# Start-up state of the expert scatter pipeline: zeroing the transposed one-hot and the y halves on the compute engines, and the semaphore counts around it

A Trainium2 kernel in raw Bass, reviewed for correctness before it was run.

## The reference

~~~python
import math
import jax, jax.numpy as jnp
from jax import lax
import numpy as np
D_MODEL = 1024
BATCH = 1
SEQ = 256
DEPTH = 2
N_SELF = DEPTH // 2
N_CROSS = DEPTH - N_SELF
N_DENSE = (DEPTH + 1) // 2
N_MOE = DEPTH // 2
CONV_WIDTH = 3
N_HEADS = 16
HEAD_DIM = D_MODEL // N_HEADS
BLOCK_Q = 128
D_FF = 2816
D_FF_EXPERT = 2816
N_EXPERTS = 8
TOP_K = 2
RMS_EPS = 1e-6
kernel_name = "yoco_shortconv_stickbreaking_moe"
def rms_norm(x, g):
    xf = x.astype(jnp.float32)
    y = xf * lax.rsqrt(jnp.mean(xf * xf, axis=-1, keepdims=True) + RMS_EPS)
    return (y * g.astype(jnp.float32)).astype(x.dtype)
def swiglu(h, w_gu, w_down):
    gate, up = jnp.split(h @ w_gu, 2, axis=-1)
    return (jax.nn.silu(gate) * up) @ w_down
def short_conv_mixer(h, w_in, conv_w, w_out):
    c_gate, val, b_gate = jnp.split(h @ w_in, 3, axis=-1)
    u = c_gate * val
    conv = lax.conv_general_dilated(
        u, conv_w[:, None, :].astype(u.dtype), window_strides=(1,),
        padding=[(CONV_WIDTH - 1, 0)], dimension_numbers=('NWC', 'WIO', 'NWC'),
        feature_group_count=D_MODEL)
    return (b_gate * conv) @ w_out
def stick_breaking_attention(q, k, v):
    seq = q.shape[1]
    scale = 1.0 / math.sqrt(HEAD_DIM)
    outs = []
    for blk in range(seq // BLOCK_Q):
        t0 = blk * BLOCK_Q
        t1 = t0 + BLOCK_Q
        qb = q[:, t0:t1].astype(jnp.float32)
        kb = k[:, :t1].astype(jnp.float32)
        vb = v[:, :t1]
        z = jnp.einsum('bqhd,bshd->bhqs', qb, kb) * scale
        t_idx = t0 + jnp.arange(BLOCK_Q)[:, None]
        s_idx = jnp.arange(t1)[None, :]
        causal = s_idx < t_idx
        log_1m_beta = jnp.where(causal, jax.nn.log_sigmoid(-z), 0.0)
        suffix = lax.cumsum(log_1m_beta, axis=3, reverse=True) - log_1m_beta
        attn = jnp.where(causal, jnp.exp(jax.nn.log_sigmoid(z) + suffix), 0.0)
        outs.append(jnp.einsum('bhqs,bshd->bqhd', attn.astype(vb.dtype), vb))
    return jnp.concatenate(outs, axis=1)
def moe_swiglu(h, w_router, w_gu, w_down):
    logits = (h @ w_router).astype(jnp.float32)
    top_val, top_idx = lax.top_k(logits, TOP_K)
    top_w = jax.nn.softmax(top_val, axis=-1)
    gates = jnp.sum(jax.nn.one_hot(top_idx, N_EXPERTS, dtype=jnp.float32) * top_w[..., None], axis=1)
    y = jnp.zeros_like(h)
    for e in range(N_EXPERTS):
        y = y + gates[:, e:e + 1].astype(h.dtype) * swiglu(h, w_gu[e], w_down[e])
    return y
def setup_inputs(seed: int = 0) -> dict:
    key = jax.random.key(seed)
    ks = jax.random.split(key, 16)
    f32 = jnp.float32
    d = D_MODEL
    def nrm(k, shape, fan_in):
        return jax.random.normal(k, shape, f32) * (fan_in ** -0.5)
    def gain(k, shape):
        return 1.0 + 0.02 * jax.random.normal(k, shape, f32)
    return {
        "x": jax.random.normal(ks[0], (BATCH, SEQ, d), f32),
        "g_mix": gain(ks[1], (DEPTH, d)),
        "g_ffn": gain(ks[2], (DEPTH, d)),
        "g_final": gain(ks[3], (d,)),
        "a_w_in": nrm(ks[4], (N_SELF, d, 3 * d), d),
        "a_conv_w": nrm(ks[5], (N_SELF, CONV_WIDTH, d), CONV_WIDTH),
        "a_w_out": nrm(ks[6], (N_SELF, d, d), d),
        "g_kv": gain(ks[7], (d,)),
        "w_kv": nrm(ks[8], (d, 2 * d), d),
        "b_w_q": nrm(ks[9], (N_CROSS, d, d), d),
        "b_w_o": nrm(ks[10], (N_CROSS, d, d), d),
        "ffn_w_gu": nrm(ks[11], (N_DENSE, d, 2 * D_FF), d),
        "ffn_w_down": nrm(ks[12], (N_DENSE, D_FF, d), D_FF),
        "moe_w_router": nrm(ks[13], (N_MOE, d, N_EXPERTS), d),
        "moe_w_gu": nrm(ks[14], (N_MOE, N_EXPERTS, d, 2 * D_FF_EXPERT), d),
        "moe_w_down": nrm(ks[15], (N_MOE, N_EXPERTS, D_FF_EXPERT, d), D_FF_EXPERT),
    }
def reference(x, g_mix, g_ffn, g_final, a_w_in, a_conv_w, a_w_out, g_kv, w_kv,
              b_w_q, b_w_o, ffn_w_gu, ffn_w_down, moe_w_router, moe_w_gu, moe_w_down):
    bsz, seq, d = x.shape
    k_shared = None
    v_shared = None
    for i in range(DEPTH):
        if i < N_SELF:
            h = rms_norm(x, g_mix[i])
            x = x + short_conv_mixer(h, a_w_in[i], a_conv_w[i], a_w_out[i])
        else:
            if i == N_SELF:
                kv = rms_norm(x, g_kv) @ w_kv
                k_shared, v_shared = jnp.split(kv, 2, axis=-1)
                k_shared = k_shared.reshape(bsz, seq, N_HEADS, HEAD_DIM)
                v_shared = v_shared.reshape(bsz, seq, N_HEADS, HEAD_DIM)
            j = i - N_SELF
            h = rms_norm(x, g_mix[i])
            q = (h @ b_w_q[j]).reshape(bsz, seq, N_HEADS, HEAD_DIM)
            o = stick_breaking_attention(q, k_shared, v_shared).reshape(bsz, seq, d)
            x = x + o @ b_w_o[j]
        h = rms_norm(x, g_ffn[i])
        if i % 2 == 0:
            x = x + swiglu(h, ffn_w_gu[i // 2], ffn_w_down[i // 2])
        else:
            m = i // 2
            y = moe_swiglu(h.reshape(bsz * seq, d), moe_w_router[m], moe_w_gu[m], moe_w_down[m])
            x = x + y.reshape(bsz, seq, d)
    return rms_norm(x, g_final)
_drawn_inputs = setup_inputs
def setup_inputs(seed=0):
    import zlib
    import numpy as np
    out = dict(_drawn_inputs(seed))
    spreads = {}
    factors = {}
    for name, (base, spread) in spreads.items():
        noise = np.random.default_rng([zlib.crc32(name.encode()), seed]).standard_normal(out[name].shape)
        drawn = base * np.exp(spread * noise) if base else spread * noise
        out[name] = __import__('jax').numpy.asarray(drawn.astype(out[name].dtype))
    for name, factor in factors.items():
        out[name] = (out[name] * factor).astype(out[name].dtype)
    return out
~~~

## The kernel before

This version passed the check below.

Parts that the change does not touch are left out, as marked.

~~~python
from contextlib import ExitStack
import concourse.bass as bass
from concourse import mybir
F32 = mybir.dt.float32
F32R = mybir.dt.float32r
I32 = mybir.dt.int32
ALU = mybir.AluOpType
ACT = mybir.ActivationFunctionType
AX = mybir.AxisListType
P = 128
SEQ = 256
D = 1024
KT = D // P
TT = SEQ // P
F = 2816
FC = 256
STEPS = F // FC
NH = 16
HD = D // NH
NE = 8
EPS = 1e-6
UNIT = 2048
HALF = UNIT // 2
RAW = 11
SPLIT = 6
CONV = 3
MAX_ITEMS = NE + 3
U_WIN = 0
U_WOUT = U_WIN + 12
U_FFN = U_WOUT + 4
U_K = U_FFN + 3 * STEPS
U_V = U_K + 4
U_Q = U_V + 4
U_WO = U_Q + 4
U_MOE = U_WO + 4
ITEM_UNITS = 3 * STEPS
SLOTS_STATIC = {
# ... lines 38 to 45 left out
SLOTS_MOE = (5, 6, 0, 1, 2, 3, 4, 7, 8, 9, 10)
# ... lines 47 to 50 left out
def prev_on_slot(u):
    found = [v for v in range(u) if slot_of(v) == slot_of(u)]
    return found[-1] if found else None
def lin(reg, by, const):
    return const + by * reg if isinstance(reg, int) else reg * by + const
ITEM_ORDER = [("gu", 0, 0), ("gu", 0, 1)]
# ... lines 57 to 59 left out
ACT_FFN = TT * STEPS
HT_NORMS = 5 * 4
SCATTER_BANK = (2, 3, 0, 1)
def tile_after(n):
    kind, j, part = ITEM_ORDER[n]
    if kind == "gu" and part == 1:
        return j if j in (0, STEPS - 1) else None
    return j + 1 if kind == "down" and j < STEPS - 2 else None
def trunk(nc, x_in, g_mix, g_ffn, g_final, w_in, conv_w, w_out, g_kv, w_kv, w_q, w_o,
          ffn_gu, ffn_down, w_router, moe_gu, moe_down, out):
    with ExitStack() as ctx:
        def sb(name, shape, dt=F32):
            return ctx.enter_context(nc.sbuf_tensor(name, shape, dt))
        def sem(name):
            return ctx.enter_context(nc.semaphore(name))
# ... lines 75 to 82 left out
        mix_lo = sb("mix_lo", [P, UNIT], F32R)
        hTf = sb("hTf", [P, 2, 512])
        act_sb = sb("act_sb", [P, 2, FC])
        actT_hi = sb("actT_hi", [P, 2, FC], F32R)
        actT_lo = sb("actT_lo", [P, 2, FC], F32R)
        ident = sb("ident", [P, P])
        neg_upto = sb("neg_upto", [P, P], F32R)
        neg_all = sb("neg_all", [P, P], F32R)
# ... lines 91 to 94 left out
        onehot_r = sb("onehot_r", [P, TT, P], F32R)
        onehotT = sb("onehotT", [P, TT, P], F32R)
        vecT = sb("vecT", [P, 64])
        small = sb("small", [P, 480])
# ... lines 99 to 129 left out
        ATT = 7 * UNIT
# ... lines 131 to 140 left out
        l_lo = [hflat_lo[:, 768 * b:768 * (b + 1)].rearrange("p (h n) -> p h n", h=2) for b in range(2)]
        y_hi, y_lo = hflat_hi[:, D:2 * D], hflat_lo[:, D:2 * D]
        mixT_hi = mix_hi[:, :].rearrange("p (c n) -> p c n", c=KT)
        mixT_lo = mix_lo[:, :].rearrange("p (c n) -> p c n", c=KT)
        xs_hi = mix_hi[:, :].rearrange("p (a n) -> p a n", a=TT)
        xs_lo = mix_lo[:, :].rearrange("p (a n) -> p a n", a=TT)
        ps = ctx.enter_context(nc.psum_tensor("ps", [P, 8, 512], F32))
        GAIN = {"mix0": 0, "mix1": 8, "ffn0": 16, "ffn1": 24, "kv": 32}
        TAP = 40
# ... lines 150 to 170 left out
        logits_ps, nmax_done, expo_done, sel_done, pos_ps, tbl_done = (
            sem("logits_ps"), sem("nmax_done"), sem("expo_done"), sem("sel_done"), sem("pos_ps"), sem("tbl_done"))
        oneh_done, onehT_ps, onehT_done = sem("oneh_done"), sem("onehT_ps"), sem("onehT_done")
        yh_done, yl_done, sc_done, comb_done = sem("yh_done"), sem("yl_done"), sem("sc_done"), sem("comb_done")
        out_done, tap_done = sem("out_done"), sem("tap_done")
        def slot(s):
# ... lines 177 to 187 left out
        def _(sp):
            def load(u, src, reg=0, units=0):
                s = slot_of(u)
                prev = u - RAW if u >= U_MOE + RAW or units == ITEM_UNITS else prev_on_slot(u)
                if prev is not None:
                    sp.wait_ge(lo_done, lin(reg, 2 * units, 2 * prev + 2))
                if len(src.shape) == 4:
# ... lines 195 to 225 left out
                load(U_FFN + 5, gu_src(ffn_gu[0], r + 2, 0), r, 3)
                load(U_FFN + 6, gu_src(ffn_gu[0], r + 2, 1), r, 3)
                load(U_FFN + 7, rows_src(ffn_down[0], r + 1), r, 3)
            load(U_K - 1, rows_src(ffn_down[0], STEPS - 1))
            for k in range(4):
                load(U_K + k, cols_src(w_kv, 256 * k))
            for k in range(4):
                load(U_V + k, rows_src(w_kv[:, D:2 * D], k))
            for k in range(4):
                load(U_Q + k, cols_src(w_q[0], 256 * k))
            for k in range(4):
                load(U_WO + k, rows_src(w_o[0], k))
            def item(gu_w, down_w, i, order=ITEM_ORDER, first=False):
                for n, (kind, j, part) in enumerate(order):
                    if first and n < RAW and slot_of(U_MOE + n) == 7:
                        sp.wait_ge(ol_done, KT)
                    load(U_MOE + n, gu_src(gu_w, j, part) if kind == "gu" else rows_src(down_w, j),
                         0 if first else i, 0 if first else ITEM_UNITS)
            item(moe_gu[0, 0], moe_down[0, 0], 0, first=True)
            with sp.Fori(1, NE) as i:
                item(moe_gu[0][i], moe_down[0][i], i)
            sp.wait_ge(tbl_done, 1)
            items = sp.value_load(table_i[0:1, 0:1], min_val=NE, max_val=MAX_ITEMS)
            with sp.If(items > NE):
                with sp.Fori(NE, items) as i:
                    e = sp.value_load(table_i[0:1, bass.ds(i - (NE - 1), 1)], min_val=0, max_val=NE - 1)
                    item(moe_gu[0][e], moe_down[0][e], i)
            item(moe_gu[0, 0], moe_down[0, 0], items, order=ITEM_ORDER[:3])
            sp.dma_start(xn[:, 0, :], g_final.rearrange("(a n) -> a n", a=1).to_broadcast([P, D])).then_inc(gf_in, 16)
            for t in range(TT):
                sp.wait_ge(out_done, t + 1)
                sp.dma_start(out[0, t * P:(t + 1) * P, :], x[:, t]).then_inc(out_s, 16)
            sp.wait_ge(out_s, 16 * TT)
        @block.gpsimd
        def _(pool):
            pool.memset(ident[:, :], 0.0)
            pool.memset(ones[:, :], 1.0)
            pool.memset(conv_u[:, :, 0:2], 0.0)
            pool.memset(lower8, 1.0)
            pool.memset(hTf[:, 0, 0:P], -1.0)
            pool.memset(onehotT[:, :, :].bitcast(F32), 0.0)
            pool.memset(item_pos, -1.0)
            pool.memset(item_gate, 0.0)
            pool.iota(iota_i[:, :], pattern=[[1, P]], base=0, channel_multiplier=0)
            pool.drain()
            pool.affine_select(out=ident[:, :], in_=ident[:, :], compare_op=ALU.not_equal, fill=1.0,
                               base=0, pattern=[[-1, P]], channel_multiplier=1)
            pool.affine_select(out=before[:, :], in_=ones[:, :], compare_op=ALU.is_gt, fill=0.0,
                               base=0, pattern=[[1, P]], channel_multiplier=-1)
            pool.affine_select(out=lower8, in_=lower8, compare_op=ALU.is_gt, fill=0.0,
                               base=0, pattern=[[1, 8], [-1, 8]], channel_multiplier=0)
            pool.affine_select(out=hTf[:, 0, P:2 * P], in_=hTf[:, 0, 0:P], compare_op=ALU.is_ge, fill=0.0,
                               base=0, pattern=[[-1, P]], channel_multiplier=1)
            pool.tensor_copy(iota[:, :], iota_i[:, :])
            pool.drain()
            pool.tensor_copy(neg_all[:, :], hTf[:, 0, 0:P])
            pool.tensor_copy(neg_upto[:, :], hTf[:, 0, P:2 * P])
            pool.tensor_copy(keep[:, 0:P], before[:, :])
            pool.tensor_copy(keep[:, P:2 * P], ones[:, :])
            pool.tensor_copy(keep[:, 2 * P:3 * P], before[:, :])
            pool.drain()
            pool.tensor_scalar(drop, keep, -1.0, 1e30, ALU.add, ALU.mult)
            pool.drain()
            pool.memset(scr8[:, 0, 0:1], 0.0).then_inc(const_done, 1)
            for c in range(KT):
                pool.wait_ge(m_done, c + 1)
                pool.tensor_tensor(lpart[c % 2], lpart[c % 2], keep.unsqueeze(1).to_broadcast([P, 2, 384]),
                                   ALU.mult).then_inc(mk_done, 1)
        @block.scalar
        def _(act):
            def split(u, reg=0, units=0, loads=0):
                s = slot_of(u)
                act.wait_ge(raw_in[s], lin(reg, 32 * loads, landed(u)))
                for h in range(2):
                    at = 2 * u + h
                    if at >= SPLIT:
                        act.wait_ge(half_used, lin(reg, 2 * units, at - SPLIT + 1))
                    act.activation(whi[:, ring(at)], slot(s)[:, h * HALF:(h + 1) * HALF],
                                   ACT.Copy).then_inc(hi_done, 1)
            def root(n):
                act.wait_ge(var_done, n + 1)
                act.activation(std, var, ACT.Sqrt).then_inc(std_done, 1)
            def h_quarter(n, q, reg=0):
                act.wait_ge(hm_done, lin(reg, 2, n + 1))
                act.activation(hT_hi[:, q // 2, 4 * (q % 2):4 * (q % 2) + 4, :],
                               hTf[:, n % 2, :].rearrange("p (k n) -> p k n", k=4), ACT.Copy).then_inc(hh_done, 1)
            def silu(gate_up_unit, bank, buf, reg=0, units=0):
                act.wait_ge(half_used, lin(reg, 2 * units, 2 * gate_up_unit + 2))
                act.activation(act_sb[:, buf, :], ps[:, bank, 0:FC], ACT.Silu).then_inc(silu_done, 1)
            def act_high(n, bank, buf, reg=0, tiles=0):
                act.wait_ge(at_done, lin(reg, tiles, n + 1))
                act.activation(actT_hi[:, buf, :], ps[:, bank, 0:FC], ACT.Copy).then_inc(ah_done, 1)
            def copy_c(m, reg=0):
                act.wait_ge(half_used, lin(reg, 6, 6 * m + 2))
                if not (isinstance(reg, int) and m == 0):
                    act.wait_ge(conv_done, lin(reg, 1, m))
                act.activation(conv_c, ps[:, 4, :].rearrange("p (c n) -> p c n", c=2), ACT.Copy).then_inc(c_copied, 1)
            def conv_high(m, reg=0):
                act.wait_ge(conv_done, lin(reg, 1, m + 1))
                act.activation(mix_hi[:, bass.ds(lin(reg, 512, 512 * m), 512)], conv_a.rearrange("p c n -> p (c n)"),
                               ACT.Copy).then_inc(ch_done, 1)
            act.wait_ge(rw_in, 16)
            act.activation(rw_hi[:, :, :], rw[:, :, :], ACT.Copy).then_inc(rh_done, 1)
            root(0)
            split(U_WIN)
# ... lines 331 to 371 left out
            for q in range(4):
                h_quarter(8 + q, q)
            def copy_cols(u, n, bank, to, scale):
                act.wait_ge(half_used, 2 * u + 2)
                act.activation(to[:, 2 * n:2 * n + 2, :], ps[:, bank, :].rearrange("p (c n) -> p c n", c=2),
                               ACT.Copy, scale=scale).then_inc(kq_copied, 1)
            split(U_K + 3)
            copy_cols(U_K, 0, 4, kT, 1.0)
# ... lines 380 to 396 left out
            def first_part(c):
                act.wait_ge(z_done, c + 1)
                if c >= 2:
                    act.wait_ge(ll_done, c - 1)
                z = ps[:, 2 * (c % 3):2 * (c % 3) + 2, 0:384]
                act.activation(lpart[c % 2], z, ACT.Abs)
                act.drain()
                act.activation(lpart[c % 2], lpart[c % 2], ACT.Exp, scale=-1.0)
                act.drain()
                act.activation(lpart[c % 2], lpart[c % 2], ACT.Ln, bias=1.0).then_inc(l_done, 1)
            def out_high(c):
                act.wait_ge(o_done, c + 1)
                act.activation(mixT_hi[:, c, :], ps[:, 6 + c % 2, 0:SEQ], ACT.Copy).then_inc(oh_done, 1)
            first_part(0)
            for c in range(KT + 2):
                if c + 1 < KT:
                    first_part(c + 1)
                if c < KT:
                    act.wait_ge(mk_done, c + 1)
                    if c >= 2:
                        act.wait_ge(s_done, c - 1)
                    act.activation(l_hi[c % 2], lpart[c % 2], ACT.Copy).then_inc(lh_done, 1)
                if 1 <= c <= KT:
                    act.wait_ge(w_done, c)
                    act.activation(wpart[(c - 1) % 2], wpart[(c - 1) % 2], ACT.Exp).then_inc(p_done, 1)
                if c >= 2:
                    out_high(c - 2)
            split(U_WO + 3)
            split(U_MOE)
            split(U_MOE + 1)
            split(U_MOE + 2)
            root(3)
            for t in range(TT):
                act.wait_ge(xn_done, 2 * 3 + t + 1)
                act.activation(xs_hi[:, t], xn[:, t], ACT.Copy).then_inc(xs_hi_done, 1)
            for q in range(4):
                h_quarter(16 + q, q)
            act.wait_ge(nmax_done, 1)
            for t in range(TT):
                act.activation(expo[:, t], logits[:, t], ACT.Exp, bias=nmax[:, t:t + 1]).then_inc(expo_done, 1)
            for q in range(2):
                h_quarter(HT_NORMS + q, q)
            act.wait_ge(tbl_done, 1)
            items = act.value_load(table_i[0:1, 0:1], min_val=NE, max_val=MAX_ITEMS)
            with act.Fori(0, items) as i:
                for n in range(3, ITEM_UNITS + 3):
                    kind, j, part = ITEM_ORDER[n - 3]
                    if kind == "gu" and part == 1:
                        silu(U_MOE + n - 3, 4 + j % 2, j % 2, i, ITEM_UNITS)
                    if kind == "gu" and part == 1 and j == 1:
                        act.wait_ge(onehT_ps, i + 1)
                        act.activation(onehotT[:, :, :].rearrange("p a b -> p (a b)"), ps[:, 3, 0:2 * P],
                                       ACT.Copy).then_inc(onehT_done, 1)
                    if kind == "gu" and part == 1 and j == STEPS - 1:
                        for q in range(2):
                            h_quarter(HT_NORMS + 2 + q, q, i)
                    done = tile_after(n - 3)
                    if done is not None:
                        act_high(ACT_FFN + done, 6 + done % 2, done % 2, i, STEPS)
                    split(U_MOE + n, i, ITEM_UNITS, 3)
                for c in range(2):
                    act.wait_ge(half_used, i * (2 * ITEM_UNITS) + 2 * (U_MOE + ITEM_UNITS))
                    act.activation(y_hi[:, 512 * c:512 * (c + 1)], ps[:, c, :], ACT.Copy).then_inc(yh_done, 1)
            root(4)
        @block.vector
        def _(dve):
            def split(u, reg=0, units=0):
                s = slot_of(u)
                for h in range(2):
                    at = 2 * u + h
                    dve.wait_ge(hi_done, lin(reg, 2 * units, at + 1))
                    dve.tensor_tensor(wlo[:, ring(at)], slot(s)[:, h * HALF:(h + 1) * HALF], whi[:, ring(at)],
                                      ALU.subtract).then_inc(lo_done, 1)
            def mean_square(n, scratch):
                for t in range(TT):
                    dve.tensor_tensor_reduce(scratch[t], x[:, t], x[:, t], 1.0, 0.0, ALU.mult, ALU.add,
                                             ssq[:, t:t + 1])
                dve.drain()
                dve.tensor_scalar(var, ssq, 1.0 / D, EPS, ALU.mult, ALU.add).then_inc(var_done, 1)
            def normalise(n):
                dve.wait_ge(std_done, n + 1)
                dve.reciprocal(rstd, std)
                dve.drain()
                for t in range(TT):
                    dve.tensor_scalar(xn[:, t], x[:, t], rstd[:, t:t + 1], None, ALU.mult).then_inc(xn_done, 1)
            def scale_quarter(n, bank, gain, q, reg=0):
                dve.wait_ge(tr_done, lin(reg, 2, n + 1))
                if n >= 2:
                    dve.wait_ge(ht_done, lin(reg, 2, n - 1))
                dve.tensor_tensor(hTf[:, n % 2, :].rearrange("p (k n) -> p k n", k=4),
                                  ps[:, bank, :].rearrange("p (k n) -> p k n", k=4), gain_of(gain, q % 2),
                                  ALU.mult).then_inc(hm_done, 1)
            def low_quarter(n, q, reg=0):
                dve.wait_ge(hh_done, lin(reg, 2, n + 1))
                k = 4 * (q % 2)
                dve.tensor_tensor(hT_lo[:, q // 2, k:k + 4, :], hTf[:, n % 2, :].rearrange("p (k n) -> p k n", k=4),
                                  hT_hi[:, q // 2, k:k + 4, :], ALU.subtract).then_inc(ht_done, 1)
            def h_transposed(n, bank0, gain):
                for q in range(5):
                    if q < 4:
                        scale_quarter(n + q, bank0 + q, gain, q)
                    if q > 0:
                        low_quarter(n + q - 1, q - 1)
            def mult(n, bank, buf, reg=0, tiles=0):
                dve.wait_ge(silu_done, lin(reg, tiles, n + 1))
                dve.tensor_tensor(act_sb[:, buf, :], act_sb[:, buf, :], ps[:, bank, FC:2 * FC],
                                  ALU.mult).then_inc(act_done, 1)
            def act_low(n, bank, buf, reg=0, tiles=0):
                dve.wait_ge(ah_done, lin(reg, tiles, n + 1))
# ... lines 506 to 513 left out
            def conv(m, reg=0):
# ... lines 515 to 517 left out
                dve.wait_ge(half_used, lin(reg, 6, 6 * m + 4))
                dve.tensor_tensor(conv_u[:, :, 2:258], conv_c, ps[:, 5, :].rearrange("p (c n) -> p c n", c=2), ALU.mult)
                dve.drain()
                if not (isinstance(reg, int) and m == 0):
                    dve.wait_ge(ch_done, lin(reg, 1, m))
                for c in range(2):
                    dve.tensor_scalar(conv_a[:, c], conv_u[:, c, 0:SEQ], tap_now[:, 0, c:c + 1], None, ALU.mult)
                dve.drain()
                for c in range(2):
                    dve.scalar_tensor_tensor(conv_b[:, c], conv_u[:, c, 1:SEQ + 1], tap_now[:, 1, c:c + 1], conv_a[:, c],
                                             ALU.mult, ALU.add)
                dve.drain()
                for c in range(2):
                    dve.scalar_tensor_tensor(conv_a[:, c], conv_u[:, c, 2:SEQ + 2], tap_now[:, 2, c:c + 1], conv_b[:, c],
                                             ALU.mult, ALU.add)
                dve.drain()
            def gate_b(m, reg=0):
                dve.wait_ge(half_used, lin(reg, 6, 6 * m + 6))
                dve.tensor_tensor(conv_a, conv_a, ps[:, 6, :].rearrange("p (c n) -> p c n", c=2),
                                  ALU.mult).then_inc(conv_done, 1)
            def conv_low(m, reg=0):
                dve.wait_ge(ch_done, lin(reg, 1, m + 1))
# ... lines 540 to 575 left out
            def ffn_step(r):
                split(U_FFN + 2, r, 3)
                split(U_FFN + 3, r, 3)
                for b in range(TT):
                    mult(b, 4 + b, b, r, TT)
                split(U_FFN + 4, r, 3)
                for b in range(TT):
# ... lines 583 to 587 left out
            for b in range(TT):
                mult(TT * (STEPS - 1) + b, 4 + b, b)
            split(U_K + 1)
            for b in range(TT):
# ... lines 592 to 647 left out
            dve.drain()
            dve.tensor_scalar(nmax, ismax, -1.0, None, ALU.mult).then_inc(nmax_done, 1)
            for t in range(TT):
                mine = logits[:, t].unsqueeze(2).to_broadcast([P, NE, NE])
# ... lines 652 to 654 left out
                dve.drain()
                dve.tensor_tensor(pair_eq, pair_eq, lower8, ALU.mult)
                dve.drain()
                dve.tensor_tensor(pair_gt, pair_gt, pair_eq, ALU.add)
                dve.drain()
                dve.tensor_reduce(rank[:, t], pair_gt, AX.X, ALU.add)
                dve.drain()
            dve.tensor_scalar(sel, rank, 1.5, None, ALU.is_lt).then_inc(sel_done, 1)
            dve.wait_ge(expo_done, TT)
            dve.wait_ge(sel_done, 1)
            dve.tensor_tensor(score, expo, sel, ALU.mult)
            dve.drain()
            dve.tensor_reduce(den, score, AX.X, ALU.add)
# ... lines 668 to 670 left out
            for t in range(TT):
                dve.tensor_scalar(item_gate[:, t, 1:1 + NE], score[:, t], rden[:, t:t + 1], None, ALU.mult)
            dve.wait_ge(pos_ps, 1)
            place = ps[:, 7, 0:2 * NE].rearrange("p (t e) -> p t e", t=TT)
            dve.scalar_tensor_tensor(posm, place, 1.0, sel, ALU.add, ALU.mult)
            dve.tensor_scalar(over, ps[:, 7, 2 * NE:3 * NE], P + 0.5, None, ALU.is_gt)
            dve.drain()
            dve.tensor_scalar(item_pos[:, :, 0:NE], posm, -1.0, None, ALU.add)
            dve.tensor_tensor(pair_gt, over.unsqueeze(1).to_broadcast([P, NE, NE]), lower8, ALU.mult)
            dve.drain()
            dve.tensor_reduce(overpos, pair_gt, AX.X, ALU.add)
            dve.drain()
            for k in range(3):
                dve.scalar_tensor_tensor(overhot[:, k], overpos, float(k), over, ALU.is_equal, ALU.mult)
            dve.drain()
            for what, to, at in ((item_pos[:, :, 0:NE], item_pos, NE), (item_gate[:, :, 1:1 + NE], item_gate, NE + 1)):
                for t in range(TT):
                    dve.tensor_tensor(scr8, overhot, what[:, t].unsqueeze(1).to_broadcast([P, 3, NE]), ALU.mult)
                    dve.drain()
                    dve.tensor_reduce(to[:, t, at:at + 3], scr8, AX.X, ALU.add)
                    dve.drain()
            dve.tensor_scalar(item_pos[:, :, NE:NE + 3], item_pos[:, :, NE:NE + 3], float(-P), None, ALU.add)
            dve.tensor_tensor(scr8, overhot, iota[:, 0:NE].unsqueeze(1).to_broadcast([P, 3, NE]), ALU.mult)
            dve.tensor_reduce(table[:, 0:1], over, AX.X, ALU.add)
            dve.drain()
            dve.tensor_reduce(table[:, 1:4], scr8, AX.X, ALU.add)
            dve.tensor_scalar(table[:, 0:1], table[:, 0:1], float(NE), None, ALU.add)
            dve.drain()
            dve.tensor_copy(table_i[:, :], table).then_inc(tbl_done, 1)
            def one_hots(item):
                dve.tensor_copy(pos_now, item_pos[:, :, bass.ds(item, 1)].rearrange("p t o -> p (t o)"))
                dve.drain()
                for t in range(TT):
                    dve.tensor_scalar(onehot[:, t], iota[:, :], pos_now[:, t:t + 1], None, ALU.is_equal)
                dve.drain()
                dve.tensor_copy(onehot_r[:, :, :], onehot[:, :, :]).then_inc(oneh_done, 1)
            def combine(r):
                dve.tensor_copy(gate_now, item_gate[:, :, bass.ds(r, 1)].rearrange("p t o -> p (t o)"))
                dve.drain()
                for q in range(4):
                    dve.wait_ge(sc_done, r * 4 + (q + 1))
                    xs = x[:, q // 2, 512 * (q % 2):512 * (q % 2) + 512]
                    dve.scalar_tensor_tensor(xs, ps[:, SCATTER_BANK[q], :], gate_now[:, q // 2:q // 2 + 1], xs,
                                             ALU.mult, ALU.add).then_inc(comb_done, 1)
            one_hots(0)
            for q in range(2):
                scale_quarter(HT_NORMS + q, 2 + q, "ffn1", q)
            for q in range(2):
                low_quarter(HT_NORMS + q, q)
            split(U_MOE + 2)
            dve.wait_ge(tbl_done, 1)
            items = dve.value_load(table_i[0:1, 0:1], min_val=NE, max_val=MAX_ITEMS)
            with dve.Fori(0, items) as i:
                for n in range(3, ITEM_UNITS + 3):
                    kind, j, part = ITEM_ORDER[n - 3]
                    if kind == "gu" and part == 1:
                        mult(ACT_FFN + j, 4 + j % 2, j % 2, i, STEPS)
                    if kind == "gu" and part == 1 and j == 0:
                        combine(i)
                    if kind == "gu" and part == 1 and j == STEPS - 1:
                        for q in range(2):
                            scale_quarter(HT_NORMS + 2 + q, 2 + q, "ffn1", q, i)
                        for q in range(2):
                            low_quarter(HT_NORMS + 2 + q, q, i)
                    done = tile_after(n - 3)
                    if done is not None:
                        act_low(ACT_FFN + done, 6 + done % 2, done % 2, i, STEPS)
                    if n == ITEM_UNITS - 5:
                        dve.wait_ge(onehT_ps, i + 1)
                        one_hots(i + 1)
                    split(U_MOE + n, i, ITEM_UNITS)
                for c in range(2):
                    dve.wait_ge(yh_done, i * 2 + (c + 1))
                    dve.tensor_tensor(y_lo[:, 512 * c:512 * (c + 1)], ps[:, c, :], y_hi[:, 512 * c:512 * (c + 1)],
                                      ALU.subtract).then_inc(yl_done, 1)
            combine(items)
            dve.drain()
            scratch = slot(10).rearrange("p (t n) -> p t n", t=TT)
            mean_square(4, [scratch[:, 0], scratch[:, 1]])
            dve.wait_ge(std_done, 5)
            dve.reciprocal(rstd, std)
            dve.wait_ge(gf_in, 16)
            dve.drain()
            for t in range(TT):
                dve.scalar_tensor_tensor(x[:, t], x[:, t], rstd[:, t:t + 1], xn[:, 0], ALU.mult,
                                         ALU.mult).then_inc(out_done, 1)
        @block.tensor
        def _(pe):
# ... lines 759 to 800 left out
            def transposes(n, bank0):
                for q in range(4):
                    pe.wait_ge(xn_done, 2 * n + q // 2 + 1)
                    for k in range(4):
                        kt = 4 * (q % 2) + k
                        last = pe.transpose(ps[:, bank0 + q, k * P:(k + 1) * P], xn[:, q // 2, kt * P:(kt + 1) * P],
                                            ident[:, :])
                    last.then_inc(tr_done, 1)
            def act_transposes(n, bank, buf, reg=0, tiles=0):
                pe.wait_ge(act_done, lin(reg, tiles, n + 1))
                for s in range(2):
                    last = pe.transpose(ps[:, bank, s * P:(s + 1) * P], act_sb[:, buf, s * P:(s + 1) * P], ident[:, :])
                last.then_inc(at_done, 1)
            pe.wait_ge(const_done, 1)
            pe.wait_ge(vec_in, 64)
            pe.transpose(ps[:, 7, 0:64], vrows, ident[0:64, 0:64]).then_inc(vecT_ps, 1)
            transposes(0, 0)
            def win_step(r, first):
# ... lines 819 to 858 left out
            for q in range(4):
                for k in range(4):
                    kt = 4 * (q % 2) + k
                    last = pe.transpose(ps[:, 4 + q, k * P:(k + 1) * P], xn[:, q // 2, kt * P:(kt + 1) * P], ident[:, :])
                last.then_inc(tr_done, 1)
            for k in range(4):
# ... lines 865 to 909 left out
                    suffix_sums(c)
                if c + 2 < KT:
                    scores(c + 2)
                if c >= 1:
                    weighted_values(c - 1)
            for k in range(4):
                pe.wait_ge(ol_done, 2 * k + 2)
                k_rows(U_WO + k, 2 * k, mix_left, TT, range(4), (k == 0, k == 3))
            transposes(3, 0)
            pe.wait_ge(ht_done, HT_NORMS)
            pe.wait_ge(rl_done, 1)
            for t in range(TT):
                for kt in range(KT):
                    for a in range(2):
                        for b in range(2):
                            last = pe.matmul(ps[:, 6, NE * t:NE * (t + 1)], (hT_hi, hT_lo)[a][:, t, kt, :],
                                             (rw_hi, rw_lo)[b][:, kt, :], start=(kt + a + b == 0),
                                             stop=(kt + a + b == KT + 1))
            last.then_inc(logits_ps, 1)
            pe.wait_ge(sel_done, 1)
            pe.matmul(ps[:, 7, 0:NE], before[:, :], sel[:, 0], start=True, stop=True)
            pe.matmul(ps[:, 7, NE:2 * NE], ones[:, :], sel[:, 0], start=True, stop=False)
            pe.matmul(ps[:, 7, NE:2 * NE], before[:, :], sel[:, 1], start=False, stop=True)
            pe.matmul(ps[:, 7, 2 * NE:3 * NE], ones[:, :], sel[:, 0], start=True, stop=False)
            pe.matmul(ps[:, 7, 2 * NE:3 * NE], ones[:, :], sel[:, 1], start=False, stop=True).then_inc(pos_ps, 1)
            def gather(item):
                pe.wait_ge(oneh_done, item + 1)
                for q in range(2):
                    for k in range(4):
                        kt = 4 * q + k
                        for n, (part, t) in enumerate(((xs_hi, 0), (xs_hi, 1), (xs_lo, 0), (xs_lo, 1))):
                            last = pe.matmul(ps[:, 2 + q, k * P:(k + 1) * P], part[:, t, kt * P:(kt + 1) * P],
                                             onehot_r[:, t, :], start=(n == 0), stop=(n == 3))
                    last.then_inc(tr_done, 1)
            def expert_down(j, i):
                pe.wait_ge(al_done, i * STEPS + (ACT_FFN + j + 1))
                k_rows(U_MOE + ITEM_ORDER.index(("down", j, 0)), 0,
                       lambda h, t: (actT_hi[:, j % 2, P * h:P * (h + 1)], actT_lo[:, j % 2, P * h:P * (h + 1)]),
                       1, (0, 1), (j == 0, j == STEPS - 1), i, ITEM_UNITS)
            def scatter(r):
                pe.wait_ge(yl_done, r * 2)
                pe.wait_ge(onehT_done, r)
                for q in range(4):
                    cols = slice(512 * (q % 2), 512 * (q % 2) + 512)
                    pe.matmul(ps[:, SCATTER_BANK[q], :], onehotT[:, q // 2, :], y_hi[:, cols], start=True, stop=False)
                    pe.matmul(ps[:, SCATTER_BANK[q], :], onehotT[:, q // 2, :], y_lo[:, cols], start=False,
                              stop=True).then_inc(sc_done, 1)
            pe.wait_ge(xs_done, TT)
            gather(0)
            pe.wait_ge(tbl_done, 1)
            items = pe.value_load(table_i[0:1, 0:1], min_val=NE, max_val=MAX_ITEMS)
            with pe.Fori(0, items) as i:
                pe.wait_ge(ht_done, i * 2 + (HT_NORMS + 2))
                for j in range(STEPS):
                    n = 0 if j == 0 else 3 * j - 1
                    pe.wait_ge(act_done, i * STEPS + (ACT_FFN + j - (1 if j == 1 else 1 if j > 1 else 0)))
                    gate_up(U_MOE + n, 1, (4 + j % 2,), i, ITEM_UNITS)
                    if j == 0:
                        scatter(i)
                    if j == 1:
                        pe.wait_ge(comb_done, i * 4 + 2)
                        for t in range(TT):
                            last = pe.transpose(ps[:, 3, t * P:(t + 1) * P], onehot[:, t, :], ident[:, :])
                        last.then_inc(onehT_ps, 1)
                        pe.wait_ge(comb_done, i * 4 + 4)
                    if j == STEPS - 1:
                        pe.wait_ge(onehT_done, i + 1)
                        gather(i + 1)
                        act_transposes(ACT_FFN + j, 6 + j % 2, j % 2, i, STEPS)
                    if j > 0:
                        expert_down(j - 1, i)
                    if j < STEPS - 1:
                        act_transposes(ACT_FFN + j, 6 + j % 2, j % 2, i, STEPS)
                expert_down(STEPS - 1, i)
            scatter(items)
_INS = ["x", "g_mix", "g_ffn", "g_final", "a_w_in", "a_conv_w", "a_w_out", "g_kv", "w_kv", "b_w_q", "b_w_o",
        "ffn_w_gu", "ffn_w_down", "moe_w_router", "moe_w_gu", "moe_w_down"]
def kernel(**inputs):
    import numpy as np
    import concourse.bacc as bacc
    from concourse.bass_utils import run_bass_kernel_spmd
    nc = bacc.Bacc("TRN2", target_bir_lowering=False, num_devices=1)
    arrays, args = {}, []
    for name in _INS:
        a = np.ascontiguousarray(inputs[name])
        arrays[f"in_{name}"] = a
        args.append(nc.dram_tensor(f"in_{name}", a.shape, mybir.dt.from_np(a.dtype), kind="ExternalInput").ap())
    args.append(nc.dram_tensor("out_y", (1, SEQ, D), F32, kind="ExternalOutput").ap())
    trunk(nc, *args)
    r = run_bass_kernel_spmd(nc, [arrays], core_ids=[0])
    return r.results[0]["out_y"]
~~~

## The change

The expert loop scatters the previous item's result at the start of each trip, so trip 0 needs a harmless "previous item". The change drops the GpSimd memset of `onehotT`. ScalarE now writes it as `ident` times zero, and VectorE writes `y_hi` and `y_lo` as `hTf` times zero. Each producer announces its start-up write with one extra increment, so the first scatter waits for real signals and every later threshold moves up by one.

~~~diff
--- before.py
+++ after.py
@@ -262,9 +262,8 @@
             pool.memset(ones[:, :], 1.0)
             pool.memset(conv_u[:, :, 0:2], 0.0)
             pool.memset(lower8, 1.0)
             pool.memset(hTf[:, 0, 0:P], -1.0)
-            pool.memset(onehotT[:, :, :].bitcast(F32), 0.0)
             pool.memset(item_pos, -1.0)
             pool.memset(item_gate, 0.0)
             pool.iota(iota_i[:, :], pattern=[[1, P]], base=0, channel_multiplier=0)
             pool.drain()
@@ -435,8 +434,10 @@
             for t in range(TT):
                 act.activation(expo[:, t], logits[:, t], ACT.Exp, bias=nmax[:, t:t + 1]).then_inc(expo_done, 1)
             for q in range(2):
                 h_quarter(HT_NORMS + q, q)
+            act.activation(onehotT[:, 0, :], ident[:, :], ACT.Copy, scale=0.0)
+            act.activation(onehotT[:, 1, :], ident[:, :], ACT.Copy, scale=0.0).then_inc(onehT_done, 1)
             act.wait_ge(tbl_done, 1)
             items = act.value_load(table_i[0:1, 0:1], min_val=NE, max_val=MAX_ITEMS)
             with act.Fori(0, items) as i:
                 for n in range(3, ITEM_UNITS + 3):
@@ -712,8 +713,10 @@
                     xs = x[:, q // 2, 512 * (q % 2):512 * (q % 2) + 512]
                     dve.scalar_tensor_tensor(xs, ps[:, SCATTER_BANK[q], :], gate_now[:, q // 2:q // 2 + 1], xs,
                                              ALU.mult, ALU.add).then_inc(comb_done, 1)
             one_hots(0)
+            dve.tensor_scalar(y_hi, hTf[:, :, :].rearrange("p a b -> p (a b)"), 0.0, None, ALU.mult)
+            dve.tensor_scalar(y_lo, hTf[:, :, :].rearrange("p a b -> p (a b)"), 0.0, None, ALU.mult).then_inc(yl_done, 1)
             for q in range(2):
                 scale_quarter(HT_NORMS + q, 2 + q, "ffn1", q)
             for q in range(2):
                 low_quarter(HT_NORMS + q, q)
@@ -946,10 +949,10 @@
                 k_rows(U_MOE + ITEM_ORDER.index(("down", j, 0)), 0,
                        lambda h, t: (actT_hi[:, j % 2, P * h:P * (h + 1)], actT_lo[:, j % 2, P * h:P * (h + 1)]),
                        1, (0, 1), (j == 0, j == STEPS - 1), i, ITEM_UNITS)
             def scatter(r):
-                pe.wait_ge(yl_done, r * 2)
-                pe.wait_ge(onehT_done, r)
+                pe.wait_ge(yl_done, r * 2 + 1)
+                pe.wait_ge(onehT_done, r + 1)
                 for q in range(4):
                     cols = slice(512 * (q % 2), 512 * (q % 2) + 512)
                     pe.matmul(ps[:, SCATTER_BANK[q], :], onehotT[:, q // 2, :], y_hi[:, cols], start=True, stop=False)
                     pe.matmul(ps[:, SCATTER_BANK[q], :], onehotT[:, q // 2, :], y_lo[:, cols], start=False,
@@ -972,9 +975,9 @@
                             last = pe.transpose(ps[:, 3, t * P:(t + 1) * P], onehot[:, t, :], ident[:, :])
                         last.then_inc(onehT_ps, 1)
                         pe.wait_ge(comb_done, i * 4 + 4)
                     if j == STEPS - 1:
-                        pe.wait_ge(onehT_done, i + 1)
+                        pe.wait_ge(onehT_done, i + 2)
                         gather(i + 1)
                         act_transposes(ACT_FFN + j, 6 + j % 2, j % 2, i, STEPS)
                     if j > 0:
                         expert_down(j - 1, i)
~~~

## The check

The check is the build for the chip, then a run in the instruction-level simulator with its race detector on. The run must end, and the outputs must be finite and agree with the reference within bounds. The ways it can end:

A. it passes
B. a data race: two accesses to the same memory (SBUF, PSUM or DRAM) that nothing orders, a PSUM bank conflict among them
C. a semaphore race: a wait that different increments can meet, or an increment or clear that is not ordered with a wait and can change what the wait sees
D. deadlock or hang: instructions wait on each other for ever, whether the build finds the cycle, the simulator stops, or the run times out
E. NaN or inf turns up in an output or on the way
F. wrong values: finite, but they differ from the reference by more than the check allows
G. a read of memory that was never written or still holds another tile's data, or an access out of bounds
H. the build refuses the kernel: no space, an operand or instruction that the hardware rules do not allow, or a check of the builder such as low-precision accumulation
I. the chip stops the program with an error

## The review, before the run

**Semaphore counts.** `yl_done` gets 1 at start-up and then 2 per trip.
- `scatter(r)` waits for `r * 2 + 1`, which is 1 on trip 0, 3 on trip 1 and `2*items + 1` at the end. Each is exactly the count after item r-1.

`onehT_done` gets 1 at start-up and then 1 per trip.
- `scatter(r)` waits for `r + 1`.
- The wait before `gather(i + 1)` is now `i + 2`, which needs trip i's own copy out of bank 3. Keeping the old `i + 1` would no longer have asked for trip i's own copy, so this threshold had to move to keep its meaning, and it did.

Each semaphore has one incrementing engine, so no other increment can satisfy a wait.

**Deadlock.** The ScalarE zeroing follows `h_quarter(HT_NORMS + q, q)` and adds no wait. The VectorE zeroing follows `one_hots(0)` and adds no wait. Both precede the loops, and the tensor engine first needs them in trip 0 at j == 0. There is no cycle.

**`y_hi` / `y_lo` storage.** They alias the second half of `hflat_hi` / `hflat_lo`, evidently `hT_hi[:, 1]` and `hT_lo[:, 1]`.
- The last readers are the router matmuls. Their final instruction increments `logits_ps`, which precedes VectorE's routing arithmetic.
- ScalarE's writes of that half are ordered by `hh_done` in `low_quarter`. VectorE's own writes are followed by many drains.
- Item quarters use q = 0, 1, hence `hT_hi[:, 0]`, which is disjoint.
- Later `y_hi` writes wait on `half_used` from after scatter(0), so write-after-write is ordered.

**`onehotT`.** It has its own tensor. `ident` reaches ScalarE through `const_done`, then `tr_done` and `hm_done`. The loop's overwrite waits for `onehT_ps`, which follows scatter(0) on the tensor engine.

**Initialisation and numerics.** Both halves of `hTf` hold finite norm-3 quarters (18 and 19), drained long before. Zero times finite is zero. `item_gate` column 0 is also zero, so `combine(0)` leaves x unchanged.

**Operands.** Both sides of the `y` operations are [P, 1024], and both ScalarE operations are [P, 128]. F32R outputs from VectorE and ScalarE, and Copy with a scale, are already used elsewhere.

**Least trusted: ordering without a drain, in two places.**

First, only the second instruction of each zeroing pair increments. The `y_hi` write and the `onehotT[:, 0, :]` write carry no increment and have no drain after them. Elsewhere the visible ScalarE and VectorE code increments every produced piece or drains. The Trainium skill's PSUM page says these queues are strict FIFO and that an attached increment fires on completion. A later completion on the same engine should therefore cover the earlier write. The tensor engine's `last.then_inc(tr_done, 1)` already depends on that form of cover.

Second, both `y` operations read all of `hTf`, and `scale_quarter(HT_NORMS + q, ...)` then overwrites it on VectorE.
- Its waits are `tr_done` >= 21 and `ht_done` >= 19. Neither covers the zeroing reads: `ht_done` was already 20, and gather(0) needs only `oneh_done`, which was raised before them.
- Only program order separates the reads from the write. That is write-after-read in one in-order pipeline.
- The Trainium skill's VectorE page reports stale same-engine reads for read-after-write, which is not this case.
- The explicit `ht_done` wait in `scale_quarter` protects the same kind of reuse, so a detector that demands completion even here would report a race.

There is no new same-engine read-after-write on the zeroed data: it is consumed only by the tensor engine, behind semaphores.

PSUM traffic is unchanged. Scatter(0) still follows `ht_done` >= `HT_NORMS + 2`, so VectorE has finished with banks 2 and 3.

Chances: A 0.66, B 0.23, C 0.02, D 0.02, E 0.01, F 0.02, G 0.01, H 0.03, I 0.00.

Forecast: A.

## The result

The version failed with a data race.

~~~text
RaceCondition: Single-core race (core 0)
WRITE(hTf) without proper synchronization with prior op READ(hTf) which is DVE instruction #389, but this WRITE is only synchronized with DVE instructions through #387.
Prior Instruction I-2787 : DVE TensorScalarPtr out=[dt.float32r@hT_lo_set+1024:[[2048, 128], [1, 1024]]] in=[dt.float32@hTf_set:[[1024, 128], [1, 1024]], 0] op0=AluOpType.mult reverse0=False op1=AluOpType.bypass reverse1=False apply_transpose=False is_tensor_scalar_addr=False is_scalar_tensor_tensor=False is_tensor_tensor_scan=False negate_second_output=False  update:S[yl_done]++1
Current Instruction I-2790 : DVE TensorTensor wait:S[ht_done]>=19 out=[dt.float32@hTf_set:[[1024, 128], [1, 512]]] in=[dt.float32@ps_set+1024:[[4096, 128], [1, 512]], dt.float32@vecT_set+24:[[64, 128], [1, 4], [0, 128]]] op=AluOpType.mult  update:S[hm_done]++1
~~~

## The repair

A later version passed the same check. Against the failing version:

~~~diff
--- before.py
+++ after.py
@@ -710,18 +710,19 @@
                 dve.drain()
                 for q in range(4):
                     dve.wait_ge(sc_done, r * 4 + (q + 1))
                     xs = x[:, q // 2, 512 * (q % 2):512 * (q % 2) + 512]
                     dve.scalar_tensor_tensor(xs, ps[:, SCATTER_BANK[q], :], gate_now[:, q // 2:q // 2 + 1], xs,
                                              ALU.mult, ALU.add).then_inc(comb_done, 1)
             one_hots(0)
             dve.tensor_scalar(y_hi, hTf[:, :, :].rearrange("p a b -> p (a b)"), 0.0, None, ALU.mult)
             dve.tensor_scalar(y_lo, hTf[:, :, :].rearrange("p a b -> p (a b)"), 0.0, None, ALU.mult).then_inc(yl_done, 1)
+            dve.wait_ge(yl_done, 1)
             for q in range(2):
                 scale_quarter(HT_NORMS + q, 2 + q, "ffn1", q)
             for q in range(2):
                 low_quarter(HT_NORMS + q, q)
             split(U_MOE + 2)
             dve.wait_ge(tbl_done, 1)
             items = dve.value_load(table_i[0:1, 0:1], min_val=NE, max_val=MAX_ITEMS)
             with dve.Fori(0, items) as i:
                 for n in range(3, ITEM_UNITS + 3):
~~~

## Why

**The fault.** The change added two VectorE reads of the whole of `hTf`, directly after `one_hots(0)`:

`dve.tensor_scalar(y_hi, hTf[:, :, :].rearrange("p a b -> p (a b)"), 0.0, None, ALU.mult)`

and the same line for `y_lo`. The next VectorE work is `scale_quarter(HT_NORMS + q, 2 + q, "ffn1", q)`, which writes `hTf`. Nothing makes that write wait for the reads to complete.

**The message.** The prior instruction writes `hT_lo_set+1024` and increments `yl_done`, so it is the `y_lo` line. The current instruction writes 512 columns of `hTf` at offset 0 from `ps_set+1024`, which is bank 2, and increments `hm_done`. That is `scale_quarter` with n = 20 and q = 0, since 20 % 2 = 0.

**The waits in front of that write:**
- `tr_done` >= 21. The increment to 21 comes from `gather(0)`, which starts after `pe.wait_ge(oneh_done, item + 1)`, that is, `oneh_done` >= 1. VectorE gives that increment on the copy to `onehot_r`, the last line of `one_hots(0)`.
- `ht_done` >= 19, from `dve.wait_ge(ht_done, lin(reg, 2, n - 1))`. It covers the old reader, `low_quarter` number 18. It says nothing of the new readers, which increment `yl_done` or nothing.

So the newest VectorE instruction the write is known to follow is the copy to `onehot_r`. The `y_hi` line comes next and the `y_lo` line after it. That fits the tool's numbers: synchronized through #387, with the unsynchronized read at #389. That #387 is that copy and #388 the `y_hi` line is inferred from this order; the message does not name them.

In short, `scale_quarter` guards its reuse of `hTf` with `ht_done`, and the change gave `hTf` readers outside that count.

**The repair.** The one added line is `dve.wait_ge(yl_done, 1)`.
- At that point `yl_done` can reach 1 only by completion of the `y_lo` instruction, so the first `scale_quarter` starts after that read.
- The same wait covers n = 21, which writes `hTf[:, 1, :]`.
- It covers the `y_hi` read as well, since that instruction is earlier in the same queue. The passing run accepts this without an increment on the `y_hi` line.
- It cannot hang, because the incrementing instruction is ahead of the wait on the same engine. The tensor engine's thresholds are unaffected, because a wait consumes nothing.

This is real ordering by a completion semaphore, so the missing order itself is cured.

**What has nothing to do with it.** The repair leaves these lines untouched, and the check passes with them: the ScalarE zeroing of `onehotT`, the removed GpSimd memset, the thresholds `r * 2 + 1`, `r + 1` and `i + 2`, and the lack of an increment on the first instruction of each zeroing pair.

**Not settled.** The failing run stops at the `y_lo` read, so it does not show whether the `y_hi` read would be reported by itself. A `dve.drain()` in place of the wait should also order the two, since the file separates other VectorE reuse that way; not run.

## On a chip

Harm on a chip is unlikely, and nothing shown demonstrates any. By the code, the racing read is multiplied by 0.0 and both the old and the new contents of `hTf` are finite, so `y_hi` and `y_lo` come out zero whichever is read. The Trainium skill's VectorE page reports stale data for a same-engine read after a write, not for a write overtaking an earlier read, so this rests mainly on the code.

## The review in hindsight

The review found the exact place and set out its mechanics correctly: the two waits, the values 21 and 19, and "Neither covers the zeroing reads." It then chose A with B at 0.23.

The step that went wrong is the weight put on "That is write-after-read in one in-order pipeline", which is true in itself, and on the remark that the skill's measurement "is not this case". What stale data a chip shows was put in place of the question of whether the detector takes program order as enough. It named the deciding evidence, "The explicit `ht_done` wait in `scale_quarter` protects the same kind of reuse", and did not follow it through.

Following it would have raised the chance of B. In the code shown, `ht_done` is incremented only in `low_quarter`, on VectorE, and `low_quarter` has already waited on VectorE for ScalarE's `hh_done`. A later `scale_quarter` on VectorE therefore needs the `ht_done` wait only against VectorE's own earlier read of `hTf`: a write-after-read on one engine. The routing code does the same with drains, for instance between `dve.tensor_reduce(to[:, t, at:at + 3], scr8, AX.X, ALU.add)` and the next write of `scr8`. A passing kernel that pays for such waits was a strong sign that the check demands them.

The other doubtful place, pairs in which only the second instruction increments, was rightly judged safe; the repaired version passes with it unchanged.

## What to carry to other kernels

When a change adds a reader to an existing buffer, find the next writer of that buffer and ask which completion that writer waits for; a semaphore that counts the old readers does not cover a new one that comes after the counted reads. In this run the detector did not take VectorE's program order as ordering for a write after a read, so look for a completion wait or another explicit fence even there. A wait by an engine on a semaphore that only the same engine increments points to a same-engine hazard that the surrounding code already guards.
